# A change to a kernel

A Trainium2 kernel in raw Bass. Each change is traced through the code before it is run; then its result is given, and at the end why.

## The inputs

From the reference program:

~~~python
D_MODEL = 1024
BATCH = 1
SEQ = 1024
DEPTH = 2
DEC_BATCH = 8
DEC_SEQ = 1
PAST_LEN = 2048
PAGE_SIZE = 128
N_MIXERS = 2
HEAD_DIM = 64
RWKV_HEADS = D_MODEL // HEAD_DIM
DECAY_LORA = 64
AAA_LORA = 64
GATE_LORA = 128
N_MIX_VEC = 6
ATT_HEADS = D_MODEL // HEAD_DIM
KV_HEADS = 4
GROUP = ATT_HEADS // KV_HEADS
WINDOW = 128
ATT_BLOCK = 128
ROPE_DIM = HEAD_DIM // 4
ROPE_THETA = 500000.0
D_FF = 4 * D_MODEL
N_RWKV = (DEPTH + N_MIXERS - 1) // N_MIXERS
N_ATTN = DEPTH // N_MIXERS
NORM_EPS = 1e-6
LNX_EPS = 64e-5
N_ADA = 6
kernel_name = 'rwkv7_swa_sink_hybrid_decode_step'
~~~

The reference program's inputs, by name, type and shape:

~~~text
x_prompt: float32 [1, 1024, 1024]
x_sample: float32 [8, 1, 1024]
c_prompt: float32 [1, 1024]
c_sample: float32 [8, 1024]
state_wkv: float32 [1, 8, 16, 64, 64]
state_shift: float32 [1, 8, 1024]
cache_k: float32 [1, 8, 128, 4, 64]
cache_v: float32 [1, 8, 128, 4, 64]
norm1_g: float32 [2, 1024]
norm2_g: float32 [2, 1024]
ada_w: float32 [2, 1024, 6144]
ada_b: float32 [2, 6144]
mlp_up: float32 [2, 1024, 4096]
mlp_down: float32 [2, 4096, 1024]
final_g: float32 [1024]
rw_mix: float32 [1, 6, 1024]
rw_wr: float32 [1, 1024, 1024]
rw_wk: float32 [1, 1024, 1024]
rw_wv: float32 [1, 1024, 1024]
rw_wo: float32 [1, 1024, 1024]
rw_w0: float32 [1, 1024]
rw_w1: float32 [1, 1024, 64]
rw_w2: float32 [1, 64, 1024]
rw_a0: float32 [1, 1024]
rw_a1: float32 [1, 1024, 64]
rw_a2: float32 [1, 64, 1024]
rw_g1: float32 [1, 1024, 128]
rw_g2: float32 [1, 128, 1024]
rw_kk: float32 [1, 1024]
rw_ka: float32 [1, 1024]
rw_rk: float32 [1, 16, 64]
rw_lnx_g: float32 [1, 1024]
rw_lnx_b: float32 [1, 1024]
at_wqkv: float32 [1, 1024, 1536]
at_bqkv: float32 [1, 1536]
at_wo: float32 [1, 1024, 1024]
at_sink: float32 [1, 16]
~~~

## The kernel

This version passes the check below. Parts that the changes do not touch are left out, as marked.

~~~python
from contextlib import ExitStack, contextmanager
import numpy as np
import concourse.bass as bass
from concourse import mybir
F32 = mybir.dt.float32
F32R = mybir.dt.float32r
ALU = mybir.AluOpType
ACT = mybir.ActivationFunctionType
AX = mybir.AxisListType.X
D = 1024
DB = D // 128
SEQ = 1024
DEC = 8
NV = 1 + DEC
TOK = SEQ + DEC
NT = 3
TT = TOK // NT
HD = 64
HEADS = D // HD
C = 64
# ... lines 21 to 24 left out
FF_GROUPS = 4
KV = 4
WIN = 128
# ... lines 28 to 48 left out
def shape_constants():
# ... lines 50 to 59 left out
    partner = np.where(d < 8, p + 8, np.where(d < 16, p - 8, p))
# ... lines 61 to 70 left out
    rot = (d < 16)[:, None]
# ... lines 72 to 78 left out
    def __init__(self, eng, sem, per=0, i=0, base=0):
        self.eng, self.sem, self.n = eng, sem, 0
# ... lines 81 to 101 left out
def build(nc, io):
    with ExitStack() as root:
        net = Net()
        net.nc, net.io, net.done = nc, io, []
        def sb(name, shape, dt=F32):
            return root.enter_context(nc.sbuf_tensor(name, shape, dt))
# ... lines 108 to 125 left out
        with ExitStack() as high:
            panels = 2 * DB * 128
            high.enter_context(nc.sbuf_tensor("below", [128, nc.sbuf_bytes_remaining // 4 - 2 * panels - 6 * TT], F32))
# ... lines 129 to 134 left out
        with ExitStack() as rwkv:
# ... lines 136 to 138 left out
            with ExitStack() as mixed:
# ... lines 140 to 146 left out
                with ExitStack() as lora:
# ... lines 148 to 151 left out
                    with ExitStack() as first:
                        net.s_lateS = nc.alloc_semaphore(name="late_shift")
                        net.X = first.enter_context(nc.sbuf_tensor("X0", [128, DB, TOK], F32))
# ... lines 155 to 173 left out
        with ExitStack() as plain:
            one = [plain.enter_context(nc.sbuf_tensor(f"one{n}", [128, DB, TOK], F32R)) for n in "HL"]
            with ExitStack() as pair:
                two = [pair.enter_context(nc.sbuf_tensor(f"two{n}", [128, DB, TOK], F32R)) for n in "HL"]
# ... lines 178 to 190 left out
class Ada:
    GROUP = 2048
    def __init__(self, net, ctx, tag, slots=4, strips=1, strip=None, ring=None, acc=None, accT=None):
        nc = net.nc
        self.net, self.slots = net, slots
        sem = lambda name: net.semaphore(f"{tag}_{name}")
        self.ring = ctx.enter_context(nc.sbuf_tensor(f"{tag}_ring", [128, slots, self.GROUP], F32)) if ring is None else ring
        self.strips = [ctx.enter_context(nc.sbuf_tensor(f"{tag}_strip{i}", [128, 512], F32))[:] for i in range(strips)] if strip is None else [strip]
        self.acc = ctx.enter_context(nc.psum_tensor(f"{tag}_acc", [128, 512], F32)) if acc is None else acc
# ... lines 200 to 217 left out
    def turn(self, pe, g):
        pe.wait_ge(self.s_strip, g + 2)
        pe.wait_ge(self.s_mod, g + 1)
        strip = self.strips[g % len(self.strips)]
        for r in range(4):
            ins = pe.transpose(self.accT[:, r, :], strip[:, r * 128:(r + 1) * 128], c_(self.net, "ident"))
        ins.then_inc(self.s_accT, 1)
# ... lines 225 to 259 left out
def stage_tail(net, layer):
# ... lines 261 to 269 left out
    LAST = (FF_GROUPS - 1) * DB
# ... lines 271 to 292 left out
    with ExitStack() as ctx:
        def sb(name, shape, dt=F32):
            return ctx.enter_context(nc.sbuf_tensor(f"t{layer}_{name}", shape, dt))
        def sem(name):
            return net.semaphore(f"t{layer}_{name}")
# ... lines 298 to 305 left out
        acc = [bank(f"acc{i}") for i in range(4)]
# ... lines 307 to 316 left out
        if layer == 0:
            net.sems.append(net.s_lateY)
            s_in, s_saved = [sem(f"in{i}") for i in range(5)], [sem(f"saved{t}") for t in range(NT)]
            s_paff, s_padd, s_mod, s_kv = sem("paff"), sem("padd"), sem("mod"), sem("kv")
            ada = Ada(net, ctx, "ada3", slots=1, ring=shared[:, 0:Ada.GROUP].unsqueeze(1), strip=shared[:, 0:512], acc=spare[1], accT=spare[2][:].rearrange("p (r c) -> p r c", r=4))
        else:
# ... lines 323 to 326 left out
            TILES = [(i * 128, 128) for i in range(SEQ // 128)] + [(SEQ, DEC)]
# ... lines 328 to 344 left out
        def place(kind, p):
            flat = lambda x: x[:].rearrange("p b t -> p (b t)")
            if kind == "o" and p < HERE:
                return [x[:, p] for x in (wH, wL)]
            if kind == "o":
                return [flat(x)[:, p * 1024:(p + 1) * 1024].rearrange("p (k m) -> p k m", k=DB) for x in (GH, GL)]
            if (kind, p) in ring_of:
                return [x[:, ring_of[kind, p] % 2] for x in (wH, wL)]
            i = p - LAST - 2 if kind == "d" else DB - 2 + p
            return [flat(x)[:, i * 1024:(i + 1) * 1024].rearrange("p (k m) -> p k m", k=DB) for x in (HH, HL)]
# ... lines 355 to 368 left out
        def _(sp):
# ... lines 370 to 424 left out
            else:
                sp.wait_ge(s_nl, 3 * DB)
                sp.dma_start(fg, io["final_g"].rearrange("(a d) -> a d", a=1).to_broadcast([128, D])).then_inc(s_fg, 16)
                for i, (at, n) in enumerate(TILES):
                    sp.wait_ge(s_fy, 2 * i + 2)
                    to = io["out_y_prompt"][0, at:at + n] if n == 128 else io["out_y_sample"].rearrange("b o d -> (b o) d")
# ... lines 431 to 452 left out
        def _(pe):
# ... lines 454 to 491 left out
            def finish(i):
# ... lines 493 to 496 left out
                for h in range(2):
                    to = spare[2 * (i % 2) + h][:].rearrange("p (q c) -> p q c", q=4)
# ... lines 499 to 898 left out
PROLOGUE = 5
# ... lines 900 to 904 left out
def mlp_rounds():
    half = [[(j, (p,)) for j in range(PROLOGUE)] for p in range(2)]
# ... lines 907 to 910 left out
def stage_last(net):
# ... lines 912 to 918 left out
    R = len(rounds)
    jobs = [("o", m, q) for q in range(4) for m in range(DB)]
    weights, ends, mids, mid_bank = [], {}, [], {}
    def add_down(r, pair, ps, wide):
# ... lines 923 to 925 left out
        units = [(m, s) for s in spans for m in range(DB)] if wide else [(m, s) for m in range(DB) for s in spans]
# ... lines 927 to 971 left out
    turn, before, piece_at = {}, {}, {}
# ... lines 973 to 980 left out
    HALVES = 2 * PROLOGUE
# ... lines 982 to 988 left out
    STEPS = ["norm0", "norm1", "gain", "shift", "T1", "T3", "T2", "T4"] + [f"c{c}" for c in range(7)]
# ... lines 990 to 993 left out
    with ExitStack() as ctx:
        def sb(name, shape, dt=F32):
            return ctx.enter_context(nc.sbuf_tensor(f"t1_{name}", shape, dt))
        def sem(name):
            return net.semaphore(f"t1_{name}")
# ... lines 999 to 1004 left out
        acc = [bank(f"acc{i}") for i in range(4)]
        spare = [bank(f"spare{i}") for i in range(4)]
        TILES = [(i * 128, 128) for i in range(SEQ // 128)] + [(SEQ, DEC)]
# ... lines 1008 to 1013 left out
        def pieces(at, of=area):
            return of[at // 56][:, at % 56 * TQ:(at % 56 + 1) * TQ]
        def combined(p, c, i, low, of=area):
# ... lines 1017 to 1020 left out
        def combined4(p, c, low, of=area):
# ... lines 1022 to 1089 left out
        def _(sp):
# ... lines 1091 to 1137 left out
            for i, (at, n) in enumerate(TILES):
# ... lines 1139 to 1142 left out
                to = io["out_y_prompt"][0, at:at + n] if n == 128 else io["out_y_sample"].rearrange("b o d -> (b o) d")
# ... lines 1144 to 1147 left out
        def _(pool):
            def low(w):
                pool.wait_ge(s_high, w + 1)
                high, to = slot(w)
# ... lines 1152 to 1154 left out
            for m in range(2, DB):
                pool.wait_ge(s_ohigh, m - 1)
                high, to = wo_place(m)
# ... lines 1158 to 1191 left out
        def _(pe):
# ... lines 1193 to 1216 left out
            def product(u):
# ... lines 1218 to 1220 left out
                half = r < HALVES
                pe.wait_ge(s_low, w + 1)
                if name == "P1":
                    out = lead(r, p)
                    if r:
                        pe.wait_ge(s_p1, turn[before[r, p], p] + 1 if r > HALVES else turn[r, ps[0]])
                elif name == "P2":
                    out = second(r, p)
                    if r:
                        pe.wait_ge(s_r11, turn[before[r, p], p] + 1 if r > HALVES else turn[r, ps[0]])
# ... lines 1231 to 1251 left out
            def hidden(u):
# ... lines 1253 to 1258 left out
                if n < 4:
                    pe.wait_ge((s_c21, s_c12)[n % 2], turn[s, ps[0] if n < 2 else ps[-1]] + 1)
# ... lines 1261 to 1267 left out
            def finish(i):
                at, n = TILES[i]
                pe.wait_ge(s_add, added[mids[R][0] + (1 + sum(at + n > z for _, z in FINAL)) * DB - 1])
                if i == 0:
                    pe.wait_ge(s_r11, len(turn))
                if 2 <= i < len(TILES) - 1:
                    left(i - 2, pe.wait_ge)
                for h in range(2):
                    to = out_bank(i, h)[:].rearrange("p (q c) -> p q c", q=4)
# ... lines 1277 to 1297 left out
        def _(act):
# ... lines 1299 to 1365 left out
            def squared(r, p, quad):
                n, x = piece_at[r, p, quad], tile_of(r, p, quad)
                act.wait_ge({"11": s_r11, "22": s_c22, "21": s_c21, "12": s_c12}[quad], turn[r, p] + 1)
# ... lines 1369 to 1453 left out
        def _(dve):
# ... lines 1455 to 1553 left out
            def after(u):
                _, r, name, p = jobs[u]
                n, t, half = turn[r, p], tmp[p], r < HALVES
# ... lines 1557 to 1565 left out
                elif name == "P7":
                    if half:
                        dve.wait_ge(s_u2, n + 1)
                    dve.tensor_tensor(t[3], new, t[2] if half else first, ALU.add).then_inc(s_u3, 1)
                elif name == "P5":
                    dve.wait_ge(s_u3, n + 1)
                    dve.tensor_tensor(t[0] if half else t[3], new, t[3], ALU.add).then_inc(s_c22, 1)
                elif name == "P4":
                    dve.tensor_tensor(t[3] if half else t[0], new, t[3] if half else first, ALU.add).then_inc(s_c21, 1)
# ... lines 1575 to 1666 left out
        self.eng, self.sem, self.n = eng, sem, 0
# ... lines 1668 to 1675 left out
def stage_front(net):
    nc, io = net.nc, net.io
    X, hx = net.X, net.hx
    with ExitStack() as ctx:
        def sb(name, shape, dt=F32):
            return ctx.enter_context(nc.sbuf_tensor(f"f_{name}", shape, dt))
        def sem(name):
            return net.semaphore(f"f_{name}")
# ... lines 1684 to 1689 left out
        wide = ctx.enter_context(nc.psum_tensor("f_wide", [128, NT, 512], F32))
# ... lines 1691 to 1693 left out
        s_zero, s_sig, s_sil, s_csil = sem("zero"), sem("sig"), sem("sil"), sem("csil")
        s_tp, s_free, s_freeA = sem("tp"), sem("free"), sem("freeA")
        s_ss, s_ms, s_root, s_inv, s_diag, s_wide = sem("ss"), sem("ms"), sem("root"), sem("inv"), sem("diag"), sem("wide")
# ... lines 1697 to 1715 left out
        def _(sp):
# ... lines 1717 to 1719 left out
            sp.wait_ge(s_zero, 1)
# ... lines 1721 to 1751 left out
        def _(pe):
            def turn(what):
                n = turns.index(what)
                bank = tp[n % 2]
                if n >= 2:
                    pe.wait_ge(s_free, n - 1)
                    if n - 2 in turn_of.values():
                        pe.wait_ge(s_freeA, turns[n - 2] + 1)
                if what == "param":
                    pe.wait_ge(s_param, 16 * sum(len(t) for t in PARAM_TABLES))
                    for t in range(3):
                        ins = pe.transpose(bank[:, t, :], param_rows[:, t, :], ident)
                    ins.then_inc(s_tp, 1)
                    return
                if what == "c":
                    pe.wait_ge(s_sil, 1)
                    src, m = crow, NV
                elif what == "xs":
                    pe.wait_ge(s_xs, 16)
                    src, m = xsrow, DEC
                elif what == "shift":
                    pe.wait_ge(s_shift, 16)
                    src, m = rows[0:DEC], DEC
                else:
                    pe.wait_ge(s_x[what], 16)
                    src, m = xrow[:, what, :], 128
                for b in range(DB):
                    ins = pe.transpose(bank[:, b, 0:m], src[:, b * 128:(b + 1) * 128], ident[0:m, 0:m])
                ins.then_inc(s_tp, 1)
# ... lines 1781 to 1817 left out
        def _(act):
# ... lines 1819 to 1834 left out
            act.wait_ge(s_zero, 3)
            act.activation(junk[0:DEC], xsrow, ACT.Square, accum_out=ss[0:DEC, DB:DB + 1]).then_inc(s_ss, 1)
            for t in range(DB):
                act.wait_ge(s_x[t], 16)
                act.wait_ge(s_ss, t + 1)
                act.activation(junk[:], xrow[:, t, :], ACT.Square, accum_out=ss[:, t:t + 1]).then_inc(s_ss, 1)
# ... lines 1841 to 1869 left out
        def _(dve):
# ... lines 1871 to 1886 left out
            def mean(h):
                dve.wait_ge(s_ss, 5 + 4 * h)
# ... lines 1889 to 1908 left out
            dve.memset(param_rows[:], 0.0).then_inc(s_zero, 1)
            dve.memset(ss[:], 0.0).then_inc(s_zero, 1)
            dve.memset(csil[:], 0.0).then_inc(s_zero, 1)
# ... lines 1912 to 1915 left out
            dve.wait_ge(s_zero, 3)
# ... lines 1917 to 1971 left out
        sem = lambda name: net.semaphore(f"{tag}_{name}")
# ... lines 1973 to 1998 left out
def stage_loras(net):
    nc, io = net.nc, net.io
    with ExitStack() as ctx:
        def sb(name, shape, dt=F32):
            return ctx.enter_context(nc.sbuf_tensor(f"lora_{name}", shape, dt))
        def sem(name):
            return net.semaphore(f"lora_{name}")
# ... lines 2006 to 2010 left out
        acc = ctx.enter_context(nc.psum_tensor("lora_accg", [128, NT, 512], F32))
# ... lines 2012 to 2014 left out
        s_w2, s_acc, s_in, s_used = sem("w2"), sem("acc"), sem("inner"), sem("used")
# ... lines 2016 to 2070 left out
        def _(pe):
# ... lines 2072 to 2095 left out
            def second(b):
                pe.wait_ge(s_w2, 64)
                pe.wait_ge(s_in, 2 * NT)
# ... lines 2099 to 2130 left out
            pe.wait_ge(s_in, 3 * NT)
# ... lines 2132 to 2145 left out
        def _(act):
# ... lines 2147 to 2161 left out
            for n in range(NT):
                act.wait_ge(s_acc, n + 1)
                act.activation(inner[64:128, n * TT:(n + 1) * TT], ps[64:128, n, 0:TT], ACT.Copy).then_inc(s_in, 1)
            for n in range(NT):
                act.activation(inner[0:64, n * TT:(n + 1) * TT], ps[0:64, n, 0:TT], ACT.Tanh).then_inc(s_in, 1)
# ... lines 2167 to 2177 left out
            for n in range(NT):
                act.wait_ge(s_acc, NT + n + 1)
                act.activation(innerg[:, n * TT:(n + 1) * TT], acc[:, n, 0:TT], ACT.Sigmoid).then_inc(s_in, 1)
# ... lines 2181 to 2230 left out
def stage_kvr(net):
# ... lines 2232 to 2234 left out
    with ExitStack() as ctx:
        def sb(name, shape, dt=F32):
            return ctx.enter_context(nc.sbuf_tensor(f"kvr_{name}", shape, dt))
        def sem(name):
            return net.semaphore(f"kvr_{name}")
# ... lines 2240 to 2260 left out
        acc = ctx.enter_context(nc.psum_tensor("kvr_acc", [128, NT, 512], F32))
# ... lines 2262 to 2268 left out
        s_sq, s_ss, s_m, s_inv, s_exp = sem("sq"), sem("ss"), sem("max"), sem("inv"), sem("exp")
# ... lines 2270 to 2454 left out
        def _(pe):
            def squares(q):
# ... lines 2457 to 2461 left out
                ins.then_inc(s_ss, 1)
# ... lines 2463 to 2473 left out
            def turn(q):
                s = q % 2
                pe.wait_ge(s_free, (V0 + q) * NT + NT)
                if q == 0:
                    pe.wait_ge(s_Mev, DB)
                    pe.wait_ge(s_m, DB)
                else:
                    pe.wait_ge(s_tev, 3 * q)
                for h in range(2):
                    for i in range(4):
                        t = (4 * h + i) * 128
                        ins = pe.transpose(tb[h][:, i, :], v[:, s, t:t + 128], ident)
                    ins.then_inc(s_t, 1)
                pe.transpose(ps[0:DEC, 2, 0:128], v[:, s, SEQ:TOK], ident).then_inc(s_t, 1)
# ... lines 2488 to 2586 left out
        def _(act):
# ... lines 2588 to 2656 left out
            for p in range(NP):
# ... lines 2658 to 2696 left out
                if p == R0 + 3:
                    act.wait_ge(s_zst[1], 16)
                    for i in range(4):
                        to = ZX[:, 1, 1024 * i:1024 * i + 1024].rearrange("p (c t) -> p c t", t=C)
                        act.dma_start(to, net.sT[8 + 2 * i:10 + 2 * i].rearrange("c b p t -> p (c b) t")).then_inc(s_XT[1], 16)
# ... lines 2702 to 2716 left out
        def _(dve):
# ... lines 2718 to 2724 left out
            def chain_a(q):
# ... lines 2726 to 2740 left out
                dve.wait_ge(s_ss, q + 1)
# ... lines 2742 to 2843 left out
class Samples:
    ROWS = HD // NCH
    LINKS = 9
    def __init__(self, net, ctx):
# ... lines 2848 to 2851 left out
        sem = lambda name: net.semaphore(f"step_{name}")
        self.rows = sb("rows", [5 * DEC, D])
        self.vec = sb("vec", [128, 6, HD])
        self.S = sb("S", [128, HD, HD])
        self.t1, self.t2, self.t3 = (sb(n, [128, self.ROWS, HD]) for n in ("t1", "t2", "t3"))
        self.sa, self.y = sb("sa", [128, self.ROWS]), sb("y", [128, HD])
        self.s_S, self.s_t, self.s_tev = sem("S"), sem("t"), sem("tev")
        self.s_rows, self.s_vec, self.s_dv, self.s_out = sem("rows"), sem("vec"), sem("dv"), sem("out")
        self.s_var, self.s_root, self.s_inv, self.s_n, self.s_yT, self.s_kept = sem("var"), sem("root"), sem("inv"), sem("n"), sem("yT"), sem("kept")
    def turn(self, pe, banks):
        for n in range(2):
            for q in range(4):
                ins = pe.transpose(banks[n][0:5 * DEC, q, :], self.net.step_cols[:, 4 * n + q, :], c_(self.net, "ident"))
            ins.then_inc(self.s_t, 1)
# ... lines 2866 to 2876 left out
    def state(self, sp, i):
        rows = HD // 4
        sp.dma_start(self.S[:, bass.ds(i * rows, rows), :], self.net.io["state_wkv"][0][:, :, bass.ds(i * rows, rows), :].rearrange("s h i j -> (s h) i j")).then_inc(self.s_S, 16)
    def step(self, dve, c, part):
# ... lines 2881 to 2885 left out
        S, t1, t2, t3, sa, y = self.S[:, rows, :], self.t1[:], self.t2[:], self.t3[:], self.sa[:], self.y[:, rows]
# ... lines 2887 to 2903 left out
    def store(self, sp):
        sp.wait_ge(self.s_dv, NCH * self.LINKS + 1)
        sp.dma_start(self.net.io["out_wkv_sample"][0].rearrange("s h i j -> (s h) i j"), self.S[:]).then_inc(self.s_out, 16)
        sp.wait_ge(self.s_out, 16)
    def normal(self, dve):
        y, sq, one, two = self.y[:], self.t1[:].rearrange("p r d -> p (r d)")[:, 0:HD], self.sa[:, 0:1], self.sa[:, 1:2]
# ... lines 2910 to 2916 left out
        dve.tensor_scalar(two, two, 1.0 / HD, LNX_EPS, ALU.mult, ALU.add).then_inc(self.s_var, 1)
# ... lines 2918 to 2934 left out
def stage_scan(net):
    nc, io = net.nc, net.io
    Q = DB // 2
    BODY = 4
    with ExitStack() as ctx:
        def sb(name, shape, dt=F32):
            return ctx.enter_context(nc.sbuf_tensor(f"c_{name}", shape, dt))
        def sem(name):
            return net.semaphore(f"c_{name}")
# ... lines 2944 to 2949 left out
        S, U = sb("S", [128, DB, HD]), sb("U", [128, DB, HD])
# ... lines 2951 to 2967 left out
        s_zero, s_ld, s_ldV = sem("zero"), [sem("ld0"), sem("ld1")], [sem("ldV0"), sem("ldV1")]
        s_next = sem("next")
        s_U, s_SA, s_D, s_Y, s_G, s_Gev = sem("U"), sem("SA"), sem("D"), sem("Y"), sem("G"), sem("Gev")
        s_Uev, s_SAev, s_sum, s_S = sem("Uev"), sem("SAev"), sem("sum"), sem("S")
# ... lines 2972 to 3004 left out
        def _(sp):
            def load(i, s, first):
                two = i * 2 + s
                if not first:
                    sp.wait_ge(s_G, two * 4 - 4)
                for c in () if first and s == 0 else range(2):
                    for n, src in enumerate((net.sBt, net.sKt)):
                        for h in range(2):
                            sp.dma_start(BK[s][at(h), :, c, at(n ^ h)], src[:, at(h), bass.ds(two * 2 * C + c * C, C)].rearrange("b p t -> p b t")).then_inc(s_ld[s], 16)
                if not first:
                    sp.wait_ge(s_Y, two * 2 + 1)
# ... lines 3016 to 3018 left out
                sp.dma_start(Z[:, s].rearrange("p c b t -> p (c b) t"), net.sT[bass.ds(two * 2, 2)].rearrange("c b p t -> p (c b) t")).then_inc(s_ldV[s], 16)
                values(sp, two, s, (1,) if first and s == 0 else range(2))
# ... lines 3021 to 3066 left out
        def _(pe):
            both = [(b, h) for b in range(DB) for h in range(2)]
            def mm(out, lhsT, rhs, k, m, start, stop):
                return pe.matmul(out, lhsT, rhs, start=start, stop=stop, skip_group_check=True, tile_position=(64 * k, 64 * m))
            def grams(c, k, i, half):
                s, cc = k // 2, k % 2
                if half == 0 and cc == 0 and c:
                    pe.wait_ge(*loaded(s, i))
                pe.wait_ge(s_Gev, c * 4 + half * 2 + 2)
                for b, h in both[8 * half:8 * half + 8]:
                    ins = mm(pG[h][:, b - 4 * half, :], BK[s][at(h), b, cc, :], AR[s][at(h), b, :, cc, :], h, 0, True, True)
# ... lines 3078 to 3088 left out
            def chunk(c, k, i, last):
                s, cc, g = k // 2, k % 2, k % 2
                def outer(first):
                    for q in range(Q):
                        for b, h in ((2 * q, 0), (2 * q + 1, 1)) if first else ((2 * q, 1), (2 * q + 1, 0)):
                            ins = mm(pY[at(b % 2), b - b % 2 + h, :], AR[s][at(h), b, 1, cc, :], S[at(h), b, :], h, b % 2, first and q == 0, False)
# ... lines 3095 to 3100 left out
                for b, h in both:
                    ins = mm(pU[at(h), b, :], AR[s][at(h), b, 0, cc, :], S[at(h), b, :], h, h, False, True)
# ... lines 3103 to 3128 left out
                turn(c, k, last)
                if not last:
                    values_in((k + 1) % BODY)
            def turn(c, k, last):
                pe.wait_ge(s_yn, c + 2)
                for q in range(Q):
                    if q == Q - 1 and not last:
                        pe.wait_ge(s_Gev, c * 4 + 10)
                        if k % 2 == 1:
                            pe.wait_ge(*loaded_V((k + 1) // 2 % 2, (c + 1) // BODY))
                    ins = pe.transpose(pT[:, q, :], Y[:, (k - Y_LAG) % BODY, q, :], ident)
                ins.then_inc(s_yT, 1)
# ... lines 3141 to 3143 left out
            smp.turn(pe, two_banks)
# ... lines 3145 to 3150 left out
            for n, bank in enumerate((quarters(pD), pK[0])):
                for q in range(4):
                    ins = pe.transpose(bank[0:HD, q, :], S[:, 4 * n + q, :], ident)
                ins.then_inc(s_T, 1)
            for k in range(Y_LAG):
                pe.wait_ge(s_yTe, NCH + k + 1)
                turn(NCH + k, k, True)
# ... lines 3158 to 3160 left out
        def _(act):
# ... lines 3162 to 3180 left out
            def turned(c, k, i, to=s_yst):
                e = (k - Y_LAG) % BODY
                slot, place = e // 2, e % 2
# ... lines 3184 to 3188 left out
                act.activation(Yt[:, slot, :, place, :].rearrange("p (q h) t -> p q h t", h=2), pT.rearrange("p q (h t) -> p q h t", h=2), ACT.Copy).then_inc(s_yTe, 1)
                if place == 1:
                    act.wait_ge(s_yTe, c + 2)
                    act.dma_start(net.sYc[:, :, bass.ds(c * C, 2 * C)].rearrange("b p t -> p b t"), Yt[:, slot].rearrange("p b c t -> p b (c t)")).then_inc(to[slot], 16)
# ... lines 3193 to 3216 left out
        def _(dve):
            dve.sem_inc(s_Y, Y0)
            dve.memset(yv[:], 1.0).then_inc(s_ydv, 1)
            dve.memset(S[:], 0.0).then_inc(s_zero, 1)
            dve.wait_ge(s_zero, 1)
# ... lines 3222 to 3226 left out
            def masked(c, g, half):
                dve.wait_ge(s_G, c * 2 + half + 1)
                b = slice(4 * half, 4 * half + 4)
                for h in range(2):
                    dve.tensor_tensor(Gm[:, g, h, b].rearrange("p b i t -> p b (i t)"), pG[h][:], mask, ALU.mult).then_inc(s_Gev, 1)
            def work(c, k, i, last):
# ... lines 3233 to 3241 left out
                dve.tensor_tensor(S[:], pD[:], S[:], ALU.add).then_inc(s_sum, 1)
# ... lines 3243 to 3245 left out
                for half in range(2):
                    b = slice(4 * half, 4 * half + 4)
                    dve.tensor_tensor(S[:, b], S[:, b], net.pend[:, b, bass.ds(c, 1)].to_broadcast([128, 4, HD]), ALU.mult).then_inc(s_S, 1)
                dve.wait_ge(smp.s_S, i * 16 + 16)
                dve.wait_ge(smp.s_vec, 96)
                for part in range(3):
                    smp.step(dve, c, part)
# ... lines 3253 to 3267 left out
            for half in range(2):
                masked(0, 0, half)
# ... lines 3270 to 3281 left out
def stage_attention(net):
    nc, io = net.nc, net.io
    TILES = SEQ // 128
    STEPS = KV * TILES
    UNITS = DB * NT
    SLOTS = 3
    with ExitStack() as ctx:
        def sb(name, shape, dt=F32):
            return ctx.enter_context(nc.sbuf_tensor(f"a_{name}", shape, dt))
        def sem(name):
            return net.semaphore(f"a_{name}")
        X, HH, HL, raw, wH, wL = net.X, net.HH, net.HL, net.raw, net.wH, net.wL
# ... lines 3294 to 3299 stand in the diff
        qd, pd = sb("qd", [128, DEC, 2, 2, 4]), sb("pd", [128, DEC, 2, 2, 4])
        KT = sb("KT", [128, 2, 2, 128])
        ST, PTs, R, diag = sb("ST", [128, 128]), sb("PTs", [128, 128]), sb("R", [128, WIN + 1]), sb("diag", [128, 128])
        mx1, nm1, es1, den1, sink1 = (sb(n, [128, 1]) for n in ("mx1", "nm1", "es1", "den1", "sink1"))
        o = sb("o", [128, 128])
        krow, ksrow = KT[:, 0].rearrange("p i w -> p (i w)"), KT[0:DEC, 1].rearrange("p i w -> p (i w)")
        ck, cv = (x.rearrange("p a t -> p (a t)")[:, 0:DEC * KV * HD].rearrange("p (s c) -> p s c", s=DEC) for x in (Q[:, 0:2], cs[:]))
        pS = [ctx.enter_context(nc.psum_tensor(f"a_pS{i}", [128, 4, 256], F32)) for i in range(2)]
        pT = ctx.enter_context(nc.psum_tensor("a_pT", [128, 4, 2, 128], F32))
        pO = ctx.enter_context(nc.psum_tensor("a_pO", [128, 2, 128], F32))
        acc = ctx.enter_context(nc.psum_tensor("a_acc", [128, 512], F32))
        flat = lambda x: x[:].rearrange("p a b -> p (a b)")
        banks = [acc[:], flat(pS[0])[:, 0:512], flat(pS[0])[:, 512:1024]]
# ... lines 3313 to 3319 stand in the diff
        s_qz, s_qd, s_pd, s_sink, s_cache = sem("qz"), sem("qd"), sem("pd"), sem("sink"), [sem("ck"), sem("cv")]
        s_kt, s_ktev, s_ss, s_ST, s_R, s_soft, s_e1, s_P1, s_PT1, s_pt1, s_o1, s_f = (sem(n) for n in ("kt", "ktev", "ss", "ST", "R", "soft", "e1", "P1", "PT1", "pt1", "o1", "f"))
        ident, ones = c_(net, "ident"), c_(net, "ones")
        at = PARAM_AT["at_bqkv"]
        third = [slice(t * TT, (t + 1) * TT) for t in range(NT)]
        LAST = KV - 1
        net.retire()
        block = ctx.enter_context(nc.Block())
        def group(n):
            return n // TILES, n % TILES
        def low_key(t):
# ... lines 3331 to 3336 stand in the diff
                return (6 * k + 6 + t,)
            return (6 * k + 8 + t,) if k < LAST and t <= 3 else ()
        @block.sync
        def _(sp):
            def partner(j):
# ... lines 3342 to 3370 stand in the diff
            sp.wait_ge(s_tvev, 4)
# ... lines 3372 to 3381 stand in the diff
            weights(5)
            for p in range(2, DB):
                partner(p + 2)
                weights(p + 4)
            sp.wait_ge(s_rot, DB + 2)
            sp.wait_ge(s_s, LAST * TILES)
            sp.wait_ge(s_qd, 2 * KV)
            for i, (x, name) in enumerate(((ck, "cache_k"), (cv, "cache_v"))):
                sp.dma_start(x, io[name][0].rearrange("s w k d -> w s (k d)")).then_inc(s_cache[i], 16)
            sp.wait_ge(s_out, 96)
            for s in range(2):
# ... lines 3393 to 3399 stand in the diff
            for s in range(DEC):
                pool.dma_start(sink1[s * HEADS:(s + 1) * HEADS, :], io["at_sink"].rearrange("a h -> h a")).then_inc(s_sink, 16)
            def sink(n):
                k, _ = group(n)
                col = sinks[:, 4 * k:4 * k + 4].rearrange("p (j a) -> p a j", a=2)
                pool.tensor_copy(S[:, n % SLOTS, :, 256:257].rearrange("p (a j) o -> p a (j o)", a=2), col).then_inc(s_sk, 1)
            def low(p):
# ... lines 3407 to 3419 stand in the diff
                    pool.wait_ge(s_e, n + 1)
                    sink(n + SLOTS)
                if k < LAST and t in (0, 3) and 2 * k + 4 + t // 3 < DB + 2:
                    low(2 * k + 4 + t // 3)
            pool.wait_ge(s_low, DB)
# ... lines 3425 to 3431 left out
        def _(pe):
# ... lines 3433 to 3442 left out
            def k_rows():
                pe.wait_ge(s_rot, 2)
# ... lines 3445 to 3466 left out
            def scores(n):
                k, t = group(n)
                first, lo = max(t - 1, 0) * 128, low_key(t)
                if n >= 2:
                    pe.wait_ge(s_m, n - 1)
                if t == 0 and k % 2 == 0:
                    pe.wait_ge(s_kd[k // 2], 64)
                if n == 1:
                    pe.wait_ge(s_kev, 2)
                pe.wait_ge(s_rot, 2 * k + 4)
                for j in range(2):
                    for a in range(2):
                        r = slice(64 * a, 64 * a + 64)
                        ins = pe.matmul(pS[n % 2][:, 2 * a + j, lo:256], Q[r, (2 * k + j) % 4, t * 128:t * 128 + 128], Kd[r, k, first:first + 256 - lo],
                                        start=True, stop=True, skip_group_check=True, tile_position=(64 * a, 0))
                ins.then_inc(s_s, 1)
            def turn(n):
                k, t = group(n)
                pe.wait_ge(s_P, n + 1)
                if n:
                    pe.wait_ge(s_pt, n)
                else:
                    pe.wait_ge(s_tvev, 4)
                for g in range(4):
                    for j in range(1 if t == 0 else 2):
                        lo = low_key(t) + 128 * j
                        ins = pe.transpose(pT[:, g, j, :], S[:, n % SLOTS, g, lo:lo + 128], ident)
                ins.then_inc(s_t, 1)
            def values(n):
# ... lines 3496 to 3502 left out
                for g in range(4):
                    a, i = g // 2, g % 2
                    for j in range(blocks):
                        ins = pe.matmul(pO[64 * a:64 * a + 64, i, :], Vt[:, t - blocks + 1 + j, k * HD:(k + 1) * HD], PT[:, g, j, :], start=(j == 0), stop=(j == blocks - 1), skip_group_check=True, tile_position=(0, 64 * a))
                ins.then_inc(s_o, 1)
            def turn_cache(s):
                if s == 0:
                    pe.wait_ge(s_cache[0], 16)
# ... lines 3511 to 3516 left out
            def sample_scores(s):
                pe.wait_ge(s_ktev, s + 1)
                if s == 0:
                    pe.wait_ge(s_qd, 2 * KV)
                for i in range(2):
                    c = 256 + s * HEADS + i * 8
                    ins = pe.matmul(acc[:, c:c + 8], KT[:, s % 2, i, :], qd[:, s, i].rearrange("p h g -> p (h g)"), start=True, stop=True, skip_group_check=True)
                ins.then_inc(s_ss, 1)
            turn_v(0)
            turn_v(1)
            for u in range(8):
# ... lines 3528 to 3569 stand in the diff
                act.wait_ge(s_raw[p % 2], 16 * (p // 2))
                act.wait_ge(s_done, NT * (p - 1))
                act.activation(wH[:, p % 2], raw[:, p % 2], ACT.Copy).then_inc(s_high, 1)
            def evict(u):
                p, t = u // NT, u % NT
# ... lines 3575 to 3581 left out
            def exps(n):
                s, lo = n % SLOTS, low_key(n % TILES)
                act.wait_ge(s_nm, n + 1)
                for g in range(4):
                    x = S[:, s, g, lo:257]
# ... lines 3587 to 3601 left out
            def cache_turned(s):
# ... lines 3603 to 3605 left out
                if s >= 2:
                    act.wait_ge(s_ss, s - 1)
# ... lines 3608 to 3622 left out
            for n in range(STEPS):
                k, t = group(n)
                two = (2 * t, 2 * t + 1) if k == LAST and t < 4 else None
                if n + 1 < STEPS:
                    exps(n + 1)
                for u in units_before(n):
# ... lines 3629 to 3655 stand in the diff
                dve.wait_ge(s_r, 2 * j + 2)
                dve.tensor_tensor(x, x, y, ALU.add).then_inc(s_rot, 1)
            def queries(k):
                i, h, s = k // 2, k % 2, 2 * k % 4
                dve.wait_ge(s_rot, 2 * k + 4)
                for a in range(2):
                    dve.tensor_copy(qd[64 * h:64 * h + 64, :, i, h, a::2].rearrange("p s j -> p j s"), Q[64 * a:64 * a + 64, s:s + 2, SEQ:TOK]).then_inc(s_qd, 1)
            def masked(n):
                s, lo = n % SLOTS, low_key(n % TILES)
                dve.wait_ge(s_s, n + 1)
                if n >= SLOTS:
                    dve.wait_ge(s_t, n - SLOTS + 1)
                m = mask[:, lo:256].unsqueeze(1).to_broadcast([128, 4, 256 - lo])
                dve.scalar_tensor_tensor(out=S[:, s, :, lo:256], in0=pS[n % 2][:, :, lo:256], scalar=SCALE, in1=m, op0=ALU.mult, op1=ALU.add).then_inc(s_m, 1)
                dve.wait_ge(s_m, n + 1)
                dve.wait_ge(s_sk, n + 1)
                dve.tensor_reduce(nm[:, s], S[:, s, :, lo:257], AX, ALU.max, negate=True).then_inc(s_nm, 1)
            def normal(n):
                s, lo = n % SLOTS, low_key(n % TILES)
# ... lines 3675 to 3677 left out
                x = S[:, s, :, lo:256]
                dve.tensor_tensor(x, x, den[:, s].unsqueeze(2).to_broadcast([128, 4, 256 - lo]), ALU.mult).then_inc(s_P, 1)
            ch = Chain(dve, s_soft)
            for j in range(4):
                rope(j)
            dve.wait_ge(s_qz, 1)
            queries(0)
            dve.wait_ge(s_in, 32)
            masked(0)
            for n in range(STEPS):
                k, t = group(n)
# ... lines 3689 to 3713 stand in the diff
            ch.link(dve.tensor_tensor(o[:], o[:], acc[:, 0:128], ALU.add))
            for h in range(2):
                for a in range(2):
                    of = o[64 * h:64 * h + 64].rearrange("p (s i b j a) -> p i b j a s", s=DEC, i=2, b=2, j=2)[:, :, h, :, a]
                    to = X[64 * a:64 * a + 64].rearrange("p (i b j) t -> p i b j t", i=2, b=2)[:, :, h, :, SEQ:TOK]
                    dve.tensor_copy(to, of).then_inc(s_f, 1)
            dve.wait_ge(s_f, 4)
            dve.wait_ge(s_x, STEPS)
_OUTS = [("y_prompt", (1, SEQ, D)), ("y_sample", (DEC, 1, D)), ("wkv_prompt", (1, 1, HEADS, HD, HD)), ("wkv_sample", (1, DEC, HEADS, HD, HD)),
         ("shift_prompt", (1, 1, D)), ("shift_sample", (1, DEC, D)), ("k_prompt", (1, 1, WIN, KV, HD)), ("k_sample", (1, DEC, WIN, KV, HD)),
         ("v_prompt", (1, 1, WIN, KV, HD)), ("v_sample", (1, DEC, WIN, KV, HD))]
def layout(nc, inputs):
    arrays, io = {}, {}
    for name, a in {**inputs, **shape_constants()}.items():
        a = np.ascontiguousarray(a)
        arrays[f"in_{name}"] = a
        io[name] = nc.dram_tensor(f"in_{name}", a.shape, F32, kind="ExternalInput").ap()
    for name, shape in _OUTS:
        io["out_" + name] = nc.dram_tensor(f"out_{name}", shape, F32, kind="ExternalOutput").ap()
# ... lines 3733 to 3741 left out
~~~

## The check

Each version is built for the chip and then run in the instruction-level simulator with its race detector on. The run must end, and the outputs must be finite and agree with the reference within bounds. A version can fail by a data race, a semaphore race, a deadlock, NaN or inf, wrong values, a read of memory that it has not written, or a refusal by the build. The simulator fills memory that was never written with NaN and refuses most reads of bytes that still belong to an earlier tile.

## Change 1, to the kernel above

~~~diff
--- before.py
+++ after.py
@@ -3294,6 +3294,7 @@
         Q, Kd, Vt = sb("Q", [128, 4, TOK]), sb("Kd", [128, KV, TOK]), sb("Vt", [128, TILES + 1, KV * HD])
         part, cs = sb("part", [128, TOK]), sb("cs", [128, 2, TOK])
         S, PT = sb("S", [128, SLOTS, 4, 257]), sb("PT", [128, 4, 2, 128])
+        parts = [part[:], S[:].rearrange("p s g c -> p (s g c)")[:, 4 * 257:4 * 257 + TOK]]
         mask, sinks = sb("mask", [128, 256]), sb("sinks", [128, HEADS])
         nm, den = sb("nm", [128, SLOTS, 4]), sb("den", [128, SLOTS, 4])
         ksmp, vsmp = sb("ksmp", [128, 2, DEC]), sb("vsmp", [128, 2, DEC])
@@ -3313,7 +3314,7 @@
         tb = [pT[:, 2 * i:2 * i + 2].rearrange("p g j c -> p (g j) c") for i in range(2)]
         rows = flat(pS[1])
         s_raw, s_high, s_low, s_done, s_q = [sem("raw0"), sem("raw1")], sem("high"), sem("low"), sem("done"), sem("q")
-        s_part, s_cs, s_in, s_kd, s_zero, s_r, s_rot = sem("part"), sem("cs"), sem("in"), [sem("kd0"), sem("kd1")], sem("zero"), sem("r"), sem("rot")
+        s_part, s_cs, s_in, s_kd, s_zero, s_r, s_rot = [sem("part0"), sem("part1")], sem("cs"), sem("in"), [sem("kd0"), sem("kd1")], sem("zero"), sem("r"), sem("rot")
         s_tv, s_tvev, s_vt, s_vtev, s_krow, s_kev, s_out, s_ks, s_vs = sem("tv"), sem("tvev"), sem("vt"), sem("vtev"), sem("krow"), sem("kev"), sem("out"), sem("ks"), sem("vs")
         s_s, s_m, s_sk, s_nm, s_e, s_dr, s_P = sem("s"), sem("m"), sem("sk"), sem("nm"), sem("e"), sem("dr"), sem("P")
         s_t, s_pt, s_o, s_x = sem("t"), sem("pt"), sem("o"), sem("x")
@@ -3331,6 +3332,10 @@
             return 128 if t == 0 else 0
         def roped(j):
             return X[:, 2 + j, :] if j < 2 else Q[:, (j - 2) % 4, :]
+        def place(j):
+            return 1 if j in (1, 3) else 0
+        def landed(j):
+            return 64 * (j // 2 + 1 if j < 4 else j - 1)
         def units_before(n):
             k, t = group(n)
             if t >= TILES - 2 and k < LAST - 1:
@@ -3342,29 +3347,30 @@
                 x = roped(j)
                 if j >= 2:
                     sp.wait_ge(s_q, 3 * (j - 1))
-                if j >= 1:
-                    sp.wait_ge(s_rot, j)
+                if j >= 2:
+                    sp.wait_ge(s_rot, j - 1 if j < 4 else j)
                 for h in range(2):
                     for a in range(2):
                         to, of = 64 * h + 8 * a, 64 * h + 8 - 8 * a
-                        sp.dma_start(part[to:to + 8], x[of:of + 8]).then_inc(s_part, 16)
+                        sp.dma_start(parts[place(j)][to:to + 8], x[of:of + 8]).then_inc(s_part[place(j)], 16)
             def weights(p):
                 if p >= 4:
                     sp.wait_ge(s_low, p - 3)
                 w = panel_of(io["at_wqkv"][0], p * 128) if p < DB else panel_of(io["at_wo"][0], (p - DB) * 128)
                 sp.dma_start(raw[:, p % 2], w).then_inc(s_raw[p % 2], 16)
-            sp.wait_ge(s_zero, 1)
+            sp.wait_ge(s_zero, 2)
             partner(0)
+            partner(1)
             for i in range(2):
                 sp.dma_start(cs[:, i, :], io["const_wide"][:, (1 + i) * TOK:(2 + i) * TOK]).then_inc(s_cs, 16)
             weights(2)
             weights(3)
             sp.dma_start(mask[:], io["const_mask"]).then_inc(s_in, 16)
             sp.dma_start(sinks[:], io["at_sink"].to_broadcast([128, HEADS])).then_inc(s_in, 16)
-            partner(1)
             for i in range(2):
                 if i:
                     partner(2)
+                sp.wait_ge(s_rot, i + 1)
                 for h in range(2):
                     for a in range(2):
                         sp.dma_start(Kd[64 * a:64 * a + 64, 2 * i + h, :], X[64 * h:64 * h + 64, 2 + i, :]).then_inc(s_kd[i], 16)
@@ -3372,10 +3378,10 @@
             sp.wait_ge(s_vtev, 2)
             sp.dma_start(io["out_v_prompt"][0, 0].rearrange("w k d -> w (k d)"), Vt[:, TILES - 1, :]).then_inc(s_out, 16)
             sp.dma_start(io["out_v_sample"][0, :, WIN - 1].rearrange("s k d -> s (k d)"), Vt[0:DEC, TILES, :]).then_inc(s_out, 16)
+            partner(3)
             sp.wait_ge(s_kev, 2)
             sp.dma_start(io["out_k_prompt"][0, 0].rearrange("w k d -> w (k d)"), krow).then_inc(s_out, 16)
             sp.dma_start(io["out_k_sample"][0, :, WIN - 1].rearrange("s k d -> s (k d)"), ksrow).then_inc(s_out, 16)
-            partner(3)
             for name in ("k", "v"):
                 sp.dma_start(io[f"out_{name}_sample"][0, :, 0:WIN - 1].rearrange("s w k d -> s (w k d)"), io[f"cache_{name}"][0, :, 1:WIN].rearrange("s w k d -> s (w k d)")).then_inc(s_out, 16)
             weights(4)
@@ -3393,7 +3399,8 @@
                 sp.wait_ge(s_raw[s], 16 * (DB // 2 + 1))
         @block.gpsimd
         def _(pool):
-            pool.memset(part[:], 0.0).then_inc(s_zero, 1)
+            for x in parts:
+                pool.memset(x, 0.0).then_inc(s_zero, 1)
             for v in range(2):
                 pool.tensor_copy(vsmp[:, v, :], X[:, v, SEQ:TOK]).then_inc(s_vs, 1)
             pool.memset(qd[:], 0.0).then_inc(s_qz, 1)
@@ -3407,13 +3414,15 @@
                 pool.wait_ge(s_high, p - 1)
                 pool.tensor_tensor(wL[:, p % 2], raw[:, p % 2], wH[:, p % 2].bitcast(F32), ALU.subtract).then_inc(s_low, 1)
             pool.wait_ge(s_in, 32)
-            for n in range(SLOTS):
-                sink(n)
+            sink(0)
             pool.wait_ge(s_rot, 2)
             for i in range(2):
                 pool.tensor_copy(ksmp[:, i, :], X[:, 2 + i, SEQ:TOK]).then_inc(s_ks, 1)
             low(2)
             low(3)
+            pool.wait_ge(s_rot, 4)
+            for n in range(1, SLOTS):
+                sink(n)
             for n in range(STEPS):
                 k, t = group(n)
                 if n + SLOTS < STEPS:
@@ -3528,42 +3537,49 @@
                 unit(u)
                 if u == 5:
                     k_rows()
+            def sample_values(half):
+                pe.wait_ge(s_pt1, 1)
+                pe.wait_ge(s_cache[1], 16)
+                for s in range(DEC // 2 * half, DEC // 2 * half + DEC // 2):
+                    for i in range(2):
+                        c = s * HEADS + i * 8
+                        ins = pe.matmul(acc[:, c:c + 8], cv[:, s, i * 128:i * 128 + 128], PTs[:, c:c + 8], start=True, stop=True, skip_group_check=True)
+                ins.then_inc(s_o1, 1)
             scores(0)
             scores(1)
             for n in range(STEPS):
                 k, t = group(n)
                 two = (2 * t, 2 * t + 1) if k == LAST and t < 4 else None
-                for u in units_before(n):
+                units = units_before(n)
+                for u in units:
                     unit(u)
                 if two:
                     turn_cache(two[0])
+                if k == LAST and 1 <= t <= 4:
+                    sample_scores(2 * t - 1)
+                if not units and n + 2 < STEPS:
+                    scores(n + 2)
+                if n == STEPS - 1:
+                    sample_values(0)
                 if n:
                     values(n - 1)
-                if n + 2 < STEPS:
+                if units and n + 2 < STEPS:
                     scores(n + 2)
                 if two:
                     sample_scores(two[0])
                     turn_cache(two[1])
-                turn(n)
-                if two:
-                    sample_scores(two[1])
                 if (k, t) == (LAST, 4):
                     pe.wait_ge(s_ST, 1)
                     pe.wait_ge(s_pd, 2)
                     pe.matmul(acc[:, WIN:WIN + 1], pd[:].rearrange("p s i h g -> p (s i h g)"), ones[:, 0:1], start=True, stop=True, skip_group_check=True)
                     pe.transpose(acc[:, 0:WIN], ST[:], ident).then_inc(s_R, 1)
-                if n == STEPS - 1:
+                if (k, t) == (LAST, 6):
                     pe.wait_ge(s_P1, 2)
                     pe.matmul(acc[:, 384:512], ones, diag[:], start=True, stop=True, skip_group_check=True)
                     pe.transpose(acc[:, 256:384], R[:, 0:WIN], ident).then_inc(s_PT1, 1)
+                turn(n)
+            sample_values(1)
             values(STEPS - 1)
-            pe.wait_ge(s_pt1, 1)
-            pe.wait_ge(s_cache[1], 16)
-            for s in range(DEC):
-                for i in range(2):
-                    c = s * HEADS + i * 8
-                    ins = pe.matmul(acc[:, c:c + 8], cv[:, s, i * 128:i * 128 + 128], PTs[:, c:c + 8], start=True, stop=True, skip_group_check=True)
-            ins.then_inc(s_o1, 1)
         @block.scalar
         def _(act):
             def high(p):
@@ -3629,27 +3645,27 @@
                     evict(u)
                 if two:
                     cache_turned(two[0])
+                if (k, t) == (LAST, 4):
+                    act.wait_ge(s_ss, DEC)
+                    act.activation(ST[:], acc[:, 256:384], ACT.Copy).then_inc(s_ST, 1)
                 if n:
                     out(n - 1)
                 if two:
                     cache_turned(two[1])
+                if (k, t) == (LAST, 6):
+                    act.wait_ge(s_PT1, 1)
+                    act.activation(PTs[:], acc[:, 256:384], ACT.Copy).then_inc(s_pt1, 1)
                 turned(n)
                 if (k, t) == (LAST, 4):
-                    act.wait_ge(s_ss, DEC)
-                    act.activation(ST[:], acc[:, 256:384], ACT.Copy).then_inc(s_ST, 1)
-                if (k, t) == (LAST, 5):
                     act.wait_ge(s_soft, 4)
                     act.activation(R[:], R[:], ACT.Exp, bias=nm1[:], accum_out=den1[:]).then_inc(s_e1, 1)
                     act.activation(es1[:], sink1[:], ACT.Exp, bias=nm1[:]).then_inc(s_e1, 1)
-                if n == STEPS - 1:
-                    act.wait_ge(s_PT1, 1)
-                    act.activation(PTs[:], acc[:, 256:384], ACT.Copy).then_inc(s_pt1, 1)
             out(STEPS - 1)
         @block.vector
         def _(dve):
             def rope(j):
-                x, y = roped(j), part[:]
-                dve.wait_ge(s_part, 64 * (j + 1))
+                x, y = roped(j), parts[place(j)]
+                dve.wait_ge(s_part[place(j)], landed(j))
                 dve.wait_ge(s_cs, 32)
                 dve.tensor_tensor(y, y, cs[:, 1, :], ALU.mult).then_inc(s_r, 1)
                 dve.tensor_tensor(x, x, cs[:, 0, :], ALU.mult).then_inc(s_r, 1)
@@ -3689,25 +3705,25 @@
                 if n + 1 < STEPS:
                     masked(n + 1)
                 normal(n)
-                if k < LAST and t in (1, 4):
-                    rope(2 * k + 4 + t // 4)
-                if k < LAST and t == 4:
+                if k < LAST and t in (1, 5):
+                    rope(2 * k + 4 + t // 5)
+                if k < LAST and t == 5:
                     queries(k + 1)
-                if (k, t) == (LAST, 5):
+                if (k, t) == (LAST, 4):
                     dve.wait_ge(s_R, 1)
                     ch.link(dve.tensor_scalar(R[:], acc[:, 0:WIN + 1], SCALE, None, ALU.mult))
                     ch.link(dve.tensor_reduce(mx1[:], R[:], AX, ALU.max))
                     dve.wait_ge(s_sink, DEC * 16)
                     ch.link(dve.tensor_tensor(mx1[:], mx1[:], sink1[:], ALU.max))
                     ch.link(dve.tensor_scalar(nm1[:], mx1[:], -1.0, None, ALU.mult))
-                if (k, t) == (LAST, 6):
+                if (k, t) == (LAST, 5):
                     dve.wait_ge(s_e1, 2)
                     ch.link(dve.tensor_tensor(den1[:], den1[:], es1[:], ALU.add))
                     ch.link(dve.reciprocal(den1[:], den1[:]))
                     dve.tensor_scalar(R[:], R[:], den1[:], None, ALU.mult).then_inc(s_P1, 1)
                     dve.wait_ge(s_P1, 1)
                     dve.tensor_scalar(diag[:], ident, R[:, WIN:WIN + 1], None, ALU.mult).then_inc(s_P1, 1)
-            dve.wait_ge(s_o1, 1)
+            dve.wait_ge(s_o1, 2)
             new = vsmp[:].rearrange("p i s -> p s i").unsqueeze(3).to_broadcast([128, DEC, 2, 8])
             dve.wait_ge(s_vs, 2)
             ch.link(dve.tensor_tensor(o[:].rearrange("p (s i c) -> p s i c", s=DEC, i=2), acc[:, 384:512].rearrange("p (s i c) -> p s i c", s=DEC, i=2), new, ALU.mult))
~~~

### Trace

Step 1. The hunks, in order.
- `parts` adds a second partner buffer: flat S elements 1028 to 2059.
- `s_part` becomes two semaphores.
- `place` and `landed` choose the buffer and its count.
- `partner` waits on s_rot ≥ j-1 for j = 2, 3. The s_zero wait becomes 2, partner(1) moves to the start, the Kd copies get `s_rot, i + 1`, and partner(3) moves ahead of the s_kev wait.
- Pool zeroes both parts; sink(1) and sink(2) move behind `s_rot, 4`.
- PE: `sample_values` in two halves; scores(n+2) before values(n-1) when there are no units; odd sample_scores move to the next step; turn(n) goes last; the R transpose moves to t = 6.
- ACT: the ST copy, PTs copy and Exp are moved.
- DVE: the second rope and queries move from t = 4 to 5, the softmax links one step earlier, and s_o1 becomes 2.

Step 2. Does parts[1] touch live S data? A slot is 4*257 = 1028 elements, so the view 1028..2059 is slot 1 plus four elements of slot 2, inside 3084. sink(0) writes columns 256, 513, 770 and 1027, all below 1028. sink(1) and sink(2) wait for `s_rot, 4`. masked(1) follows queries(0), whose `s_rot, 2k+4` wait is 4 and covers rope(3)'s last read. The alias is ordered.

Step 3. Are the bytes of parts[1] written before rope(1)? Pool memsets all partitions, and `sp.wait_ge(s_zero, 2)` precedes the DMAs. partner(1) reads X[:,3]; partner(0) reads its neighbour X[:,2] with no wait, and rope(0) does not write X[:,3]. DVE's view is not exposed to unwritten bytes.

Step 4. Counts. Buffer 0 takes j = 0, 2, 4, 5 ... 9, at 64, 128, 192, 256 ... 512. `landed` gives 64, 128, 192, 256 ... 64*8 = 512. Buffer 1 takes j = 1, 3: 64, 128. partner(2) needs rot 1 (rope 0 done), partner(3) rot 2 (rope 1 done), partner(4) rot 4, partner(5) rot 5. No two DMA groups of one semaphore are in flight together.

Step 5. Kd copies. Copy i = 0 needs rope(0) and gets rot 1; i = 1 gets rot 2. The removed partner(1) wait is thus replaced. partner(3) needs s_q 6, from units 0..5, which PE issues before k_rows; it does not depend on s_kev. Pool's wait for rot 4 follows low(2) and low(3), and rope(3) needs only panels 0 and 1. No cycle.

Step 6. Later ropes. rope(9) is at (2,5). PE at (2,6) has no units and issues scores(24), waiting for s_rot 10. DVE reaches rope(9) after masked(2,6) and normal(2,5); scores(2,6) was issued at (2,4), and partner(9) needs s_q 24, with unit 23 at (2,3). It proceeds. In general scores(n+2) waits s_m n+1, met by masked(n) in DVE's previous trip.

Step 7. Q slots. Unit 6k+12 at (k,6) overwrites slot 2k%4; scores(k,7), its last group-k reader, is issued at (k,5), and eviction follows the later matmul on the in-order PE. The slot is free.

Step 8. Softmax handoffs. At (LAST,4), sample_scores(7) precedes the s_ST wait, and ACT's ST copy needs s_ss 8 and precedes out and turned. DVE links follow s_R; Exp follows s_soft 4; DVE at t = 5 waits s_e1 2; PE at t = 6 waits s_P1 2; ACT then waits s_PT1 before turned(6). sample_values(0) waits s_pt1. The chain has no cycle, and s_o1 reaches 2 before DVE reads acc.

Step 9. The moved odd sample_scores. Before, PE in group LAST ran turn_cache(2t), sample_scores(2t), turn_cache(2t+1), turn, sample_scores(2t+1). Each sample_scores(s) waits `s_ktev, s + 1`, so the eviction of cache turn s was over before the next turn or score. Now at t = 1 PE runs turn_cache(2), then sample_scores(1), whose wait is s_ktev ≥ 2, covering only evictions 0 and 1. ACT may run cache_turned(2) meanwhile; its printed wait is `s_ss, s - 1` = 1, met by sample_scores(0).

Step 10. Which PSUM does turn_cache write? Its lines are left out, so the destination has to be weighed from printed ones. PSUM is full: pS takes 4 banks, pT 2, pO 1, acc 1. pT: the old order issued turn(n) directly after turn_cache(2t+1), and turn's printed waits are only s_P and s_pt, so a cache block there would be overwritten. pS: scores(n+2) came between turn_cache(2t) and its eviction wait, with only s_m and s_rot; both pS tensors are used whole. pO: values(n-1) comes between too, though its waits are hidden. acc: sample scores start at column 256, leaving 0..255, exactly two 128-column transposes. acc is by far the best fit; pO cannot be excluded by printed lines.

Step 11. With acc, sample_scores(1) writes columns 272..287 on all 128 partitions while ACT's cache_turned(2) may read columns 0..255 of the same 2 KiB bank. The Trainium skill's PSUM page says that a TensorE write and a ScalarE read in one bank and quadrant collide even on disjoint columns. s_ktev ≥ 2 is no order against eviction 2, and s_ss ≥ 1 is none against sample_scores(1). The same pairing returns at t = 2 (turn 4, scores 3) and t = 3 (turn 6, scores 5). At t = 4 there is no new cache turn. If turn_cache relied on the preceding sample_scores for its eviction wait, turn_cache(2) would also overwrite block 1 while ACT reads it.

Step 12. KT slots. cache_turned(2) writes KT[:,0], last read by sample_scores(0), covered by s_ss 1; sample_scores(1) reads KT[:,1], rewritten by cache_turned(3) after s_ss 2. SBUF stays ordered.

Step 13. Weighing. The S alias, the split counts and the moved softmax steps close. The remaining place is the acc bank between cache_turned(2t) and sample_scores(2t-1), unordered in both directions and dependent on the unseen destination. The forecast is a race report for a PSUM bank conflict, with real doubt left by the hidden lines.

Verdict before the run: it fails with a data race (chance of passing: 36 in 100).

### Result

The version failed with a data race.

~~~text
PsumBankConflict: PSUM bank conflict (core 0): Activation READ(a_acc) and the earlier PE WRITE(a_acc) both use PSUM bank 7, partitions 0-31, and nothing orders them: the earlier instruction is PE instruction #11919 and engine Activation is only synchronized with PE instructions through #11917.
Prior Instruction I-21461 :  PE Matmult out=[dt.float32@a_acc_set+280:[[512, 128], [1, 8]]] in=[dt.float32@a_qd_set+24:[[128, 128], [1, 8]], dt.float32@a_KT_set+384:[[512, 128], [1, 128]]] start_tensor_calc=True stop_tensor_calc=True tile_size=(128, 128) tile_position=(0, 0)  update:S[a_ss]++1
Current Instruction I-22066 : ACT Activation wait:S[a_ss]>=1 out=[dt.float32@a_KT_set:[[512, 128], [1, 256]]] in=[dt.float32@a_acc_set:[[512, 128], [1, 256]], 0, 1, 0] func=ActivationFunctionType.Copy  update:S[a_ktev]++1
~~~

## Trying a fix

Steps 9 to 11 found it. Column 280 is 256 + 16 + 8, so PE #11919 is `sample_scores(1)`, i = 1; ACT's `s_ss` >= 1 counts only `sample_scores(0)`. #11917 is likely `turn_cache(2)`. The odd scores must precede `turn_cache(two[0])`; this mends t = 2 and 3 too.

~~~diff
--- before.py
+++ after.py
@@ -3554,8 +3554,8 @@
                 for u in units:
                     unit(u)
+                if k == LAST and 1 <= t <= 4:
+                    sample_scores(2 * t - 1)
                 if two:
                     turn_cache(two[0])
-                if k == LAST and 1 <= t <= 4:
-                    sample_scores(2 * t - 1)
                 if not units and n + 2 < STEPS:
                     scores(n + 2)
~~~

`sample_scores(2t-1)` now waits for `s_ktev` 2t, which ACT reaches in its previous trip, and only then comes `turn_cache(2t)`. The likely left-out ACT wait on that turn then also covers the scores, so the bank is handed over in both directions. Counts and space stay unchanged, and no cycle appears. A fault in the moved softmax tail, or in a hidden wait, could still surface; the printed handoffs there close. Chance of passing: 87 in 100.

The patched version passed the check.

The pass confirms the new order of `sample_scores(2 * t - 1)` and `turn_cache(two[0])`; the patched version was not run on a chip. The patch cures the fault. It gives up only starting the even cache turn before the odd score; the odd score still follows the `turn(n)` of the trip before. The wait that hands the turn to ACT, and the instruction behind #11917, were guesses at left-out lines, marked as likely.

## Why change 1 failed

The deciding rule is on the Trainium skill's PSUM page: a TensorE write and a ScalarE read that meet in one bank and quadrant raise an error even on disjoint columns, so a chip is exposed when they overlap (not run). The kernel before the change was protected by position: the odd score closed one trip, and the next cache turn opened the following one.

The trace in hindsight. The forecast of the trace was right, and steps 9 to 11 decided it. Step 10 inferred acc for the hidden `turn_cache` output; the message bears this out with ACT's read of 256 columns from the start of acc. Steps 6 and 7 leaned partly on the left-out body of `unit` and the left-out eviction lines; the placement of the units is printed in full in `units_before`. The repeats at t = 2 and t = 3 follow from the code and were not reported. Step 11's second fault, the overwriting of block 1 during its eviction, hangs on hidden waits and stays unsettled for the failing version. The patched version does not have it, because the odd score's `s_ktev` wait now comes before the even cache turn.

To carry over. When a matmul is moved past the instruction that signals a reader on another engine of the same PSUM bank and quadrant, check that the two are still ordered, even where the columns are disjoint: either the reader's waits cover the matmul, or the matmul waits until the read is over.
